# A change to a kernel

A Trainium2 kernel in raw Bass. Each change is traced through the code before it is run; then its result is given, and at the end why.

## The inputs

From the reference program:

~~~python
D_MODEL = 1024
BATCH = 1
SEQ = 256
DEPTH = 1
N_META = 16
RET_HEADS = 8
RET_QK_DIM = 128
RET_V_DIM = 128
RET_CHUNK = 128
ROPE_BASE = 10000.0
LRU_WIDTH = D_MODEL
LRU_BLOCKS = 4
LRU_BLOCK = LRU_WIDTH // LRU_BLOCKS
CONV_WIDTH = 4
LRU_C = 8.0
FFN_HIDDEN = ((8 * D_MODEL // 3 + 255) // 256) * 256
RET_QK = RET_HEADS * RET_QK_DIM
RET_V = RET_HEADS * RET_V_DIM
IN_COLS = 2 * RET_QK + 2 * RET_V + 2 * LRU_WIDTH + 2 * D_MODEL
NORM_EPS = 1e-6
CHUNK = 64
D_MIX = D_MODEL
D_MLSTM = D_MIX // 2
N_MLSTM_HEADS = 4
DH_MLSTM = D_MLSTM // N_MLSTM_HEADS
CONV_W = 4
D_GMLP = D_MIX - D_MLSTM
N_GMLP_GROUPS = 8
DG_GMLP = D_GMLP // N_GMLP_GROUPS
GMLP_BLOCK = 128
D_IN = 4 * D_MLSTM + 2 * N_MLSTM_HEADS + 2 * D_GMLP
N_EXPERT_GROUPS = 4
EXPERTS_PER_GROUP = 8
N_EXPERTS = N_EXPERT_GROUPS * EXPERTS_PER_GROUP
TOP_K = 2
D_FF_EXPERT = 512
MOE_BLOCK = 128
EPS = 1e-6
_drawn_inputs = setup_inputs
def setup_inputs(seed=0):
    out = dict(first_inputs(seed))
    for name, value in second_inputs(seed + 1).items():
        if name != "x":
            out[name + "_2"] = value
    return out
def setup_inputs(seed=0):
    import zlib
    import numpy as np
    out = dict(_drawn_inputs(seed))
    spreads = {}
    factors = {'lru_ba': 64.0,
     'lru_bx': 44.841,
     'b_igate_2': 64.0,
     'g_mlstm_out_2': 12.014,
     'g_gmlp_v_2': 49.28,
     'b_spatial_2': 64.0,
     'g_gmlp_out_2': 11.611,
     'b_router_group_2': 48.812,
     'b_router_expert_2': 24.703,
     'final_g_2': 8.382,
     'ffn_norm_w': 2.741,
     'norm2_g_2': 7.123}
    for name, (base, spread) in spreads.items():
        noise = np.random.default_rng([zlib.crc32(name.encode()), seed]).standard_normal(out[name].shape)
        drawn = base * np.exp(spread * noise) if base else spread * noise
        out[name] = __import__('jax').numpy.asarray(drawn.astype(out[name].dtype))
    for name, factor in factors.items():
        out[name] = (out[name] * factor).astype(out[name].dtype)
    return out
~~~

## The kernel

This version passes the check below. Parts that the changes do not touch are left out, as marked.

~~~python
from contextlib import ExitStack
import numpy as np
import concourse.bass as bass
from concourse import mybir
F32 = mybir.dt.float32
F32R = mybir.dt.float32r
ALU = mybir.AluOpType
ACT = mybir.ActivationFunctionType
AX = mybir.AxisListType
P = 128
D = 1024
KT = D // P
T = 256
NM = 16
TT = T + NM
# ... lines 16 to 31 left out
def tables():
    f = np.float32
    inv = (f(10000.0) ** (-np.arange(0, 128, 2, dtype=f) / f(128))).astype(f)
    ang = (np.arange(TT, dtype=f)[:, None] * inv[None, :]).astype(f)
    cos, sin = np.cos(ang).astype(f), np.sin(ang).astype(f)
    rot = np.zeros((P, 2, TT), f)
# ... lines 38 to 40 left out
    d = np.arange(TT)[None, :] - np.arange(P)[:, None]
# ... lines 42 to 65 left out
    return {
        "rot": rot.reshape(P, 2 * TT), "dec": dec.astype(f).reshape(P, H1 * TT),
# ... lines 68 to 121 left out
def build(nc, io, out):
    with ExitStack() as ctx:
# ... lines 124 to 128 left out
        R = sb("R", [P, NREG, RSZ])
        xm = R[0:NM, 3, 0:1024]
        RB = sb("RB", [P, TT])
# ... lines 132 to 140 left out
        with ExitStack() as cut:
# ... lines 142 to 144 left out
            ah, al = sbr("ah", [P, KT, TT]), sbr("al", [P, KT, TT])
# ... lines 146 to 160 left out
        def flat(v):
            return v.rearrange("p a b -> p (a b)")
# ... lines 163 to 168 left out
        square = flat(st[:, 2:4, :])
        lruT = R[:, 4, 0:8 * 275].rearrange("p (a b) -> p a b", a=8)
        rotC, rotS = st[:, 0, 0:TT], st[:, 1, 0:TT]
        vm = st[0:NM, 2:4, :].rearrange("p a b -> p (a b)")
        cT, rT, iT = reg(3, 8 * TT, 8), reg(8, 8 * TT, 8), reg(9, 8 * TT, 8)
        aT, tT = reg(4, 8 * TT, 8), reg(2, 8 * TT, 8)
        dec = reg(7)[:, 0:H1 * TT].rearrange("p (a b) -> p a b", a=H1)
        kT, qT, V = reg(1, 8 * TT, 8), reg(6, 2048, 8), reg(5, 2048, 2)
# ... lines 177 to 179 left out
        zf = iT[:, :, NM:TT]
# ... lines 181 to 197 left out
        XH = flat(al)[:, 0:2048].rearrange("p (a k q) -> p a k q", a=2, k=KT)
        XL = flat(bh).rearrange("p (a k q) -> p a k q", a=2, k=KT)
# ... lines 200 to 240 left out
        s_sa, s_sc, s_sqr = sem("scan_act"), sem("scan_dve"), sem("scan_sqrt")
# ... lines 242 to 433 left out
        def gpsimd(e):
# ... lines 435 to 445 left out
            for dst, src in (
                    (st[:, 0:2, 0:TT], io["rot"].rearrange("p (a b) -> p a b", a=2)),
# ... lines 448 to 457 left out
            e.dma_start(reg(7)[:, 0:H1 * TT], io["dec"]).then_inc(s_dec, 16)
# ... lines 459 to 493 left out
        def tensor(e):
# ... lines 495 to 519 left out
            def columns(name, q, x):
# ... lines 521 to 523 left out
                o = psum[b][:, at:at + TT - a]
# ... lines 525 to 527 left out
                for k in range(KT):
                    e.matmul(o, l[:, k, :], x[0][:, k, a:TT], start=k == 0, stop=False)
                    e.matmul(o, h[:, k, :], x[1][:, k, a:TT], start=False, stop=False)
                    t = e.matmul(o, h[:, k, :], x[0][:, k, a:TT], start=False, stop=k == KT - 1)
# ... lines 532 to 561 left out
            def lru_gates(k):
# ... lines 563 to 568 left out
                for x in range(2):
                    if k:
                        e.wait_ge(s_gate, 2 * (k - 1) + x + 1)
                    for c in range(2):
                        t = e.matmul(psum[6 + x][:, 0:TT], w_lru[:, x, g, c, j * P:(j + 1) * P], cT[:, 2 * g + c, :],
                                     start=c == 0, stop=c == 1)
                    t.then_inc(s_gm, 1)
            def scores(h):
# ... lines 577 to 583 left out
                e.matmul(psum[5][:, 0:128], kT[:, h, NM + P:TT], qT[:, h, P:2 * P], start=True, stop=True).then_inc(s_hs, 1)
# ... lines 585 to 667 left out
            def m_turn(half):
                e.wait_ge(s_m, 2 * half + 2)
                e.wait_ge(s_gl, 4)
                for g in range(2):
                    turn4((2, 5, 6, 7)[2 * half + g], GB, 4 * half + 2 * g).then_inc(s_mt, 1)
# ... lines 673 to 785 left out
            def ws_turn(half):
                e.wait_ge(s_spa, 16)
                if half == 0:
                    e.wait_ge(s_qc, 4)
                b = 6 + half
                for g in range(4):
                    t = turn(psum[b][:, g * P:(g + 1) * P], wsp[:, 4 * half + g, :], P)
# ... lines 793 to 816 left out
            def spatial(half):
                e.wait_ge(s_vn, 3)
                e.wait_ge(s_ws, 2)
                b = 6 + half
                for g in range(4 * half, 4 * half + 4):
# ... lines 822 to 824 left out
            def y_turn(half):
                if half:
# ... lines 827 to 831 left out
                for g in range(2):
                    turn4((2, 5)[g] if half else (6, 7)[g], Y, 4 * half + 2 * g).then_inc(s_yt, 1)
# ... lines 834 to 894 left out
            def experts(NQ):
                SEL, SELT, WCOL, XG, YH, YL, SW, HP, HT = expert_tiles()
# ... lines 897 to 1052 left out
            e.wait_ge(s_cf, 2)
            over = e.value_load(flag[0:1, 0:1], min_val=0, max_val=1)
            with e.If(over == 1):
                experts(PAIRS[0])
            with e.Else():
                experts(PAIRS[1])
        def expert_tiles():
            SW, WCOL = R[:, 3, 1536:2048].rearrange("p (i n) -> p i n", i=2), sml[:, 16:18]
            XG = [R[:, a, 0:2048].rearrange("p (k n) -> p k n", k=8) for a in (2, 5)]
            YH, YL = flat(bl)[:, 0:1024], flat(bl)[:, 1024:2048]
            HT = R[:, 3, 0:512].rearrange("p (k n) -> p k n", k=4)
            return sel2[:, :, :, :], selt[:, :, :], WCOL, XG, YH, YL, SW, tmpb[:, 0, :], HT
        def scalar(e):
            Copy = ACT.Copy
            def total(src, dst, m=P, w=D):
                return e.activation(square[0:m, 0:w], src, ACT.Square, accum_out=dst)
            state = [0]
            def hi():
                c = state[0]
                if c == len(pieces):
                    return
                state[0] += 1
                i, k, kn, n = pieces[c]
                if i == 0:
                    e.wait_ge(s_first[c], 16)
                elif c == PIECES[i][0]:
                    e.wait_ge(*ring_turn(i))
                if c >= NW:
                    e.wait_ge(s_mm, USED[c - NW])
                e.activation(cut_view(wh, c), ring_piece(c), Copy).then_inc(s_hi, 1)
            def two(g, dst, b, sem_in, sem_out):
                e.wait_ge(sem_in, g % 4 + 1)
                e.activation(dst, psum[b][:, :].rearrange("p (a b) -> p a b", a=2), Copy).then_inc(sem_out, 1)
            def norm_hi(k):
                e.wait_ge(s_nt, k + 1)
                e.activation(ah[:, k, :], psum[3 + k % 5][:, 0:TT], Copy, scale=pc("mix_norm_w", k)).then_inc(s_nh, 1)
            def x_hi(r, j0, b, dst, scale):
                e.wait_ge(s_nt, 8 * r + j0 + 2)
                for k in (j0, j0 + 1):
                    e.activation(dst[:, k, :], psum[b][:, (k - j0) * T:(k - j0 + 1) * T], Copy,
                                 scale=pc(scale, k)).then_inc(s_nh, 1)
            e.dma_start(prow[0][0:8, :], par_rows(first_cut[0])).then_inc(s_mix, 16)
            e.dma_start(desc, io["desc"]).then_inc(s_desc, 16)
            for name, page, at, n in cuts[0::2]:
                e.dma_start(prow[page][at:at + n, :], par_rows(name)).then_inc(s_par, 16)
            e.wait_ge(s_parT, 1)
            for k in range(4):
                norm_hi(k)
            for k in (4, 6):
                hi()
                norm_hi(k)
                norm_hi(k + 1)
            hi()
            for i in range(3):
                m = SPAN[i][1]
                if i:
                    e.wait_ge(s_sq, i)
                else:
                    e.wait_ge(s_xc[0], 48)
                    e.wait_ge(s_xc[1], 32)
                total(xm if i == 0 else X[:, i - 1, :], sml[0:m, i:i + 1], m).then_inc(s_sq, 1)
            def softplus(x):
                if x == 0:
                    e.wait_ge(s_spl, 1)
                    e.activation(tmp8, tmp8, ACT.Exp, scale=-1.0).then_inc(s_spa_, 1)
                else:
                    e.wait_ge(s_spl, 3)
                    e.activation(tmp8, tmp8, ACT.Ln).then_inc(s_spa_, 1)
            def lru_gates(k):
                for x, (o, bn) in enumerate(((rT, "lru_ba"), (iT, "lru_bx"))):
                    e.wait_ge(s_gm, 2 * k + x + 1)
                    e.activation(o[:, k, :], psum[6 + x][:, 0:TT], ACT.Sigmoid, bias=pc(bn, k)).then_inc(s_gate, 1)
            def v_out(c):
                for x, i in enumerate((1, 2, 0)):
                    m = SPAN[i][1]
                    e.wait_ge(s_mm, ACC[f"v{c}", i])
                    e.wait_ge(s_np, 3)
                    o = vm[:, c * 512:(c + 1) * 512] if i == 0 else V[:, i - 1, c * 512:(c + 1) * 512]
                    e.activation(o, psum[(3, 0)[c] + x][0:m, :], Copy, scale=sml[0:m, i:i + 1]).then_inc(s_ea, 1)
            def head_out(h):
# ... lines 1133 to 1139 stand in the diff
                    e.activation(st[:, i, 256:384], psum[b][:, i * P:(i + 1) * P], ACT.Square,
                                 accum_out=ssq[:, i, h:h + 1]).then_inc(s_hc, 1)
                e.activation(O[:, :, h * P:(h + 1) * P], psum[b][:, 0:2 * P].rearrange("p (a b) -> p a b", a=2),
                             Copy).then_inc(s_hc, 1)
            def gate_out(name, dst, c, func, scaled=False):
                b = PROJ[NAMES.index(name)][2]
                for i in (1, 2):
                    e.wait_ge(s_mm, ACC[name, i])
                    e.activation(dst[:, i - 1, c * 512:(c + 1) * 512], psum[b[i - 1]][:, :], func,
                                 scale=sml[:, i:i + 1] if scaled else 1.0).then_inc(s_ea, 1)
            def decays(half):
                e.wait_ge(s_gate, 8 * half + 8)
                e.wait_ge(s_conv, 32)
                e.wait_ge(s_spl, 6)
# ... lines 1154 to 1163 stand in the diff
            for q in range(4):
                if q >= 2:
                    softplus(q - 2)
                hi()
            for q in range(4):
                hi()
                lru_gates(2 * q)
                lru_gates(2 * q + 1)
                if q == 2:
                    decays(0)
            v_out(0)
            for q in range(4):
                hi()
                if q == 0:
                    decays(1)
                if q == 1:
                    roots(0)
                if q == 3:
                    roots(1)
            v_out(1)
            for q in range(16):
                hi()
# ... lines 1186 to 1192 stand in the diff
                if q >= 2:
                    head_out(q - 1)
            gate_out("gr1", GR, 1, ACT.Silu, True)
            for q in range(4):
                hi()
                if q in (1, 2):
                    head_out(q + 2)
            gate_out("gb0", GB, 0, ACT.Sigmoid, True)
            for q in range(4):
                hi()
                if q in (1, 2):
                    head_out(q + 4)
            gate_out("gb1", GB, 1, ACT.Sigmoid, True)
            def z_hi(k):
                e.wait_ge(s_zm, k + 1)
                e.activation(bh[:, k, :], zf[:, k, :], Copy).then_inc(s_zh, 1)
            def z_gelu(k):
                e.wait_ge(*OUT[f"lg{k // 4}", k % 4])
                e.activation(LG[:, k, :], LG[:, k, :], ACT.Gelu_apprx_tanh).then_inc(s_zg, 1)
            for k in range(KT):
                hi()
                if k == 0:
                    head_out(7)
                z_gelu(k)
                if k:
                    z_hi(k - 1)
            for q in range(4):
                hi()
                if q == 0:
                    z_hi(7)
            for q in range(4):
                hi()
            for q in range(4):
                if q == 1:
                    for g in range(4):
                        two(g, bh[:, 2 * g:2 * g + 2, :], (2, 5, 6, 7)[g], s_gt, s_gh)
                hi()
            e.wait_ge(s_ho, 8)
            gate_out("ga0", GA, 0, ACT.Sigmoid, True)
            for q in range(4):
                hi()
            gate_out("ga1", GA, 1, ACT.Sigmoid, True)
            for q in range(4):
                hi()
            for q in range(4):
                hi()
                if q == 2:
                    for g in range(2):
                        two(g, ah[:, 2 * g:2 * g + 2, 0:T], (2, 5, 6, 7)[g], s_mt, s_mh)
            for q in range(4):
                hi()
                if q == 0:
                    for g in range(2, 4):
                        two(g, ah[:, 2 * g:2 * g + 2, 0:T], (2, 5, 6, 7)[g], s_mt, s_mh)
            for q in range(4):
                hi()
                if q == 2:
                    x_hi(1, 0, 2, bh, "ffn_norm_w")
                    x_hi(1, 2, 5, bh, "ffn_norm_w")
            for i in (1, 2):
                e.wait_ge(*OUT["wo1", i])
                e.wait_ge(s_sq, 2 + i)
                total(X[:, i - 1, :], sml[:, i:i + 1]).then_inc(s_sq, 1)
            def hidden_hi(j):
                nk = (512 if j < 5 else 256) // P
                for i in (1, 2):
                    e.wait_ge(s_ft, 2 * j + i)
                    e.activation(ah[:, 4 * (j % 2):4 * (j % 2) + nk, (i - 1) * P:i * P],
                                 psum[1 + i][:, 0:nk * P].rearrange("p (a c) -> p a c", a=nk), Copy).then_inc(s_fh, 1)
            for j in range(7):
                n = 512 if j < 5 else 256
                if j < 6:
                    for q, _ in enumerate(pieces_of(f"g{j}")):
                        if j and q == 1:
                            hidden_hi(j - 1)
                        hi()
                        if j == 0 and q == 0:
                            x_hi(1, 4, 6, bh, "ffn_norm_w")
                            x_hi(1, 6, 7, bh, "ffn_norm_w")
                    if j == 0:
                        e.wait_ge(s_np, 4)
                    for i in (1, 2):
# ... lines 1275 to 1277 left out
                        e.activation(gates2(i)[:, 0:n], psum[i - 1][:, 0:n], ACT.Silu, scale=sml[:, i:i + 1]).then_inc(s_ea, 1)
# ... lines 1279 to 1296 left out
            for c in range(2):
# ... lines 1298 to 1307 left out
                e.activation(QK[:, 0, c * 512:(c + 1) * 512], psum[3 * c][:, :], Copy, scale=sml[:, 1:2]).then_inc(s_ea, 1)
            e.wait_ge(s_gif, 1)
            for i in range(2):
                t = e.activation(sml[:, 112 + 8 * i:120 + 8 * i], psum[2][:, 8 * i:8 * i + 8], Copy, scale=sml[:, 1 + i:2 + i])
# ... lines 1312 to 1316 left out
            e.activation(rows(2), rows(2), ACT.Exp, scale=-1.0).then_inc(s_ra, 1)
# ... lines 1318 to 1323 left out
            e.activation(rows(0), rows(0), ACT.Exp, scale=-1.0).then_inc(s_ra, 1)
# ... lines 1325 to 1330 left out
            e.activation(flat(cqT), flat(cqT), ACT.Silu).then_inc(s_cs, 1)
# ... lines 1332 to 1342 left out
            for i in (1, 2):
                e.wait_ge(s_mm, ACC["vm", i])
                e.activation(VE[:, i - 1, :, 0:128], psum[i - 1][:, :].rearrange("p (h d) -> p h d", h=4),
                             Copy, scale=sml[:, i:i + 1]).then_inc(s_ea, 1)
# ... lines 1347 to 1350 left out
            def y_hi(g, j0, b):
                e.wait_ge(s_yt, g + 1)
                for j in (j0, j0 + 1):
                    s_ = pc("g_mlstm_out_2", j) if j < 4 else pc("g_gmlp_out_2", j - 4)
                    t = e.activation(ah[:, j, 0:T], psum[b][:, (j - j0) * 256:(j - j0 + 1) * 256], Copy, scale=s_)
# ... lines 1356 to 1373 left out
            for i in range(2):
                e.activation(XH[:, i], X8[:, i], Copy, scale=sml[:, 1 + i:2 + i]).then_inc(s_xh, 1)
# ... lines 1376 to 1380 left out
            def experts(NQ):
                SEL, SELT, WCOL, XG, YH, YL, SW, HP, HT = expert_tiles()
                NG = NQ // 2
                def gather_out(g, kk):
# ... lines 1385 to 1387 left out
                    for k in (2 * kk, 2 * kk + 1):
                        t = e.activation(XG[g % 2][:, k, :], psum[2][:, (k % 2) * 256:(k % 2 + 1) * 256], Copy,
                                         scale=g2rows[:, k:k + 1])
                    t.then_inc(s_xga, 1)
                for p in range(NQ):
# ... lines 1393 to 1406 left out
                    for n in range(2):
                        e.wait_ge(s_ch, 6 * p + 5 + n if p == NQ - 1 else 6 * p + 6)
                        e.activation(YH[:, n * 512:(n + 1) * 512], psum[3 - n][:, :], Copy,
                                     scale=WCOL[:, p % 2:p % 2 + 1]).then_inc(s_ypa, 1)
# ... lines 1411 to 1421 left out
        def vector(e):
            mult, add, sub = ALU.mult, ALU.add, ALU.subtract
            state = [0]
            def lo():
                c = state[0]
                if c == len(pieces):
                    return
                state[0] += 1
                i, k, kn, n = pieces[c]
                e.wait_ge(s_hi, c + 1)
                e.tensor_tensor(cut_view(wl, c), ring_piece(c), cut_view(wh, c), sub).then_inc(s_lo, 1)
            def two(g, dst, src, b, sem_in, sem_out):
                e.wait_ge(sem_in, g + 1)
                e.tensor_tensor(dst, psum[b][:, :].rearrange("p (a b) -> p a b", a=2), src, sub).then_inc(sem_out, 1)
            def mean(v, n):
                return e.tensor_scalar(v, v, 1.0 / n, EPS, mult, add)
            def norm_lo(k):
                e.wait_ge(s_nh, k + 1)
                e.scalar_tensor_tensor(al[:, k, :], psum[3 + k % 5][:, 0:TT], pc("mix_norm_w", k), ah[:, k, :], mult,
                                       sub).then_inc(s_nl, 1)
            def x_lo(r, j0, b, scale):
                e.wait_ge(s_nh, 8 * r + j0 + 2)
                for k in (j0, j0 + 1):
                    e.scalar_tensor_tensor(bl[:, k, :], psum[b][:, (k - j0) * T:(k - j0 + 1) * T], pc(scale, k), bh[:, k, :],
                                           mult, sub).then_inc(s_nl, 1)
            e.wait_ge(s_part, 1)
            e.tensor_copy(par[:, 0:8], psum[7][:, 0:8]).then_inc(s_parT, 1)
            e.wait_ge(s_parT, 1)
            for k in range(4):
                norm_lo(k)
            for k in (4, 6):
                lo()
                norm_lo(k)
                norm_lo(k + 1)
            lo()
            for i in range(3):
                v = sml[0:SPAN[i][1], i:i + 1]
                e.wait_ge(s_sq, i + 1)
                mean(v, D).then_inc(s_nv, 1)
            e.memset(lruT[:, :, 0:3], 0.0).then_inc(s_lpad, 1)
            lam = par[:, col["lru_lambda"]:col["lru_lambda"] + 8]
            def parameters():
                e.wait_ge(s_part, 2)
                e.tensor_copy(par[:, 8:128 + n_page2], psum[7][:, 0:120 + n_page2]).then_inc(s_parT, 1)
                e.wait_ge(s_parT, 2)
                e.tensor_tensor(par[:, P + n_page2:P + n_page2 + 8], par[:, col["final_norm_w"]:col["final_norm_w"] + 8],
                                par[:, col["norm1_g_2"]:col["norm1_g_2"] + 8], mult).then_inc(s_parT, 1)
            def softplus(x):
                if x == 0:
                    e.scalar_tensor_tensor(tmp8, lam, -1.0, lam, mult, ALU.max).then_inc(s_spl, 1)
                if x == 1:
                    e.wait_ge(s_spa_, 1)
                    e.tensor_scalar(tmp8, tmp8, 1.0, None, add).then_inc(s_spl, 1)
                    e.tensor_scalar(ttt, lam, -1.0, 0.0, mult, ALU.max).then_inc(s_spl, 1)
                if x == 2:
                    e.wait_ge(s_spa_, 2)
                    e.wait_ge(s_spl, 3)
                    e.tensor_tensor(ttt, ttt, tmp8, add).then_inc(s_spl, 1)
                    e.wait_ge(s_spl, 4)
                    e.tensor_scalar(spl, ttt, 8.0, None, mult).then_inc(s_spl, 1)
                    e.tensor_scalar(nspl, ttt, -8.0, None, mult).then_inc(s_spl, 1)
            def scales_wide():
                e.wait_ge(s_np, 3)
                for i in range(3):
                    m = SPAN[i][1]
                    e.tensor_copy(tmpb[0:m, 0, i * P:(i + 1) * P], sml[0:m, i:i + 1].broadcast_to([m, P])).then_inc(s_rbc, 1)
            def scales_rows():
                e.wait_ge(s_rbt, 1)
                e.tensor_copy(RB[:, :], psum[6][:, 0:TT]).then_inc(s_rb, 1)
                e.wait_ge(s_rb, 1)
            def rot_scale():
                e.wait_ge(s_c, 144)
                for v in (rotC, rotS):
                    e.tensor_tensor(v, v, RB[:, :], mult).then_inc(s_rots, 1)
            def lin_out(k):
                n = f"lru{k // 4}"
                b = PROJ[NAMES.index(n)][2][k % 4]
                e.wait_ge(s_mm, ACC[n, k % 4])
                e.tensor_tensor(lruT[:, k, 3:275], psum[b][:, 0:TT], RB[:, :], mult).then_inc(s_ev, 1)
            def conv(k):
                e.wait_ge(*OUT[f"lru{k // 4}", k % 4])
                if k == 0:
                    e.wait_ge(s_lpad, 1)
                    e.wait_ge(s_parT, 2)
                    e.wait_ge(s_sq, 3)
                e.tensor_scalar(cT[:, k, :], lruT[:, k, 0:TT], pc("conv_w", k), pc("conv_b", k), mult, add).then_inc(s_conv, 1)
                for j in range(1, 4):
                    e.wait_ge(s_conv, 4 * k + j)
                    e.scalar_tensor_tensor(cT[:, k, :], lruT[:, k, j:j + TT], pc("conv_w", 8 * j + k), cT[:, k, :], mult,
                                           add).then_inc(s_conv, 1)
# ... lines 1512 to 1527 stand in the diff
            def scan5(k, after):
                e.wait_ge(s_sc, after)
                e.tensor_tensor_scan(iT[:, k, :], aT[:, k, :], iT[:, k, :], 0.0, mult, add).then_inc(s_sc, 1)
            def rotate(name, q):
                h = 4 * int(name[1]) + q
                b = PROJ[NAMES.index(name)][2][q]
                if name[0] == "q":
                    n, o = 2, qT[:, h - 1:h + 1, :]
                    x, w = (v.rearrange("p (h t) -> p h t", h=2) for v in (psum[b][:, :], tmpb[:, h // 2 % 2, :]))
                    c, s = (v[:, NM:TT].unsqueeze(1).broadcast_to([P, 2, T]) for v in (rotC, rotS))
                else:
                    o, x, w, c, s = kT[:, h, :], psum[b][:, 0:TT], tmpb[:, h % 2, 0:TT], rotC, rotS
                if name == "q0" and q == 1:
                    e.wait_ge(s_rots, 2)
                    e.wait_ge(s_gm, 16)
                e.wait_ge(s_mm, ACC[name, q])
                e.tensor_tensor(o, x, c, mult)
                e.tensor_tensor(w[0:64], x[64:P], s[64:P], mult)
                e.tensor_tensor(w[64:P], x[0:64], s[0:64], mult).then_inc(s_ev, 1)
                e.wait_ge(*OUT[name, q])
                e.tensor_tensor(o, o, w, add).then_inc(s_qk, 1)
            def decay(h):
                s = h % 2
                if h == 0:
                    e.wait_ge(s_dec, 16)
                e.wait_ge(s_hs, 2 * h + 1)
                if h >= 2:
                    e.wait_ge(s_ho, h - 1)
                e.tensor_tensor(st[0:NM, s, 0:256], psum[2][0:NM, 0:256], dec[0:NM, h, NM:TT], mult)
                e.tensor_tensor(tmpb[:, s, 0:256], psum[2][:, 256:512], dec[:, h, 0:256], mult)
                e.wait_ge(s_hs, 2 * h + 2)
                e.tensor_tensor(tmpb[:, s, 256:384], psum[5][:, 0:128], dec[:, h, 0:128], mult).then_inc(s_hd, 1)
            lo()
            scales_wide()
            lo()
            parameters()
            softplus(0)
            lo()
            scales_rows()
            lin_out(0)
            conv(0)
            lo()
            for k in range(1, 5):
                lin_out(k)
                conv(k)
                lo()
                if k >= 3:
                    softplus(k - 2)
            lin_out(5)
            conv(5)
            lo()
            lin_out(6)
            conv(6)
            lin_out(7)
            conv(7)
            lo()
            lo()
            rot_scale()
# ... lines 1586 to 1623 stand in the diff
            lo()
            lo()
            lo()
            decay(0)
            lo()
            decay(1)
            for q in range(4):
                lo()
                if q >= 2:
                    decay(q)
            for q in range(4):
                lo()
                if q in (1, 2):
                    decay(q + 3)
            for q in range(4):
                lo()
                if q in (1, 2):
                    decay(q + 5)
            def z_scale(k):
                n = f"lg{k // 4}"
                b = PROJ[NAMES.index(n)][2][k % 4]
                e.wait_ge(s_mm, ACC[n, k % 4])
                e.tensor_tensor(LG[:, k, :], psum[b][:, 0:T], RB[:, NM:TT], mult).then_inc(s_ev, 1)
# ... lines 1647 to 1653 stand in the diff
                e.tensor_tensor(bl[:, k, :], zf[:, k, :], bh[:, k, :], sub).then_inc(s_zl, 1)
            def o_norm(i):
                if i == 0:
                    e.wait_ge(s_hc, 24)
                    mean(sml[:, 48:64], 128).then_inc(s_on, 1)
                    e.wait_ge(s_op, 1)
                    for c in range(2):
                        e.wait_ge(*OUT[f"gr{c}", 2])
                o3 = O[:, i, :].rearrange("p (h d) -> p h d", h=8)
                e.tensor_tensor(o3, o3, ssq[:, i, :].unsqueeze(2).broadcast_to([P, 8, P]), mult).then_inc(s_og, 1)
                e.wait_ge(s_og, 2 * i + 1)
                e.tensor_tensor(GR[:, i, :], GR[:, i, :], O[:, i, :], mult).then_inc(s_og, 1)
            for k in range(KT):
                lo()
                z_scale(k)
                if k:
                    z_product(k - 1)
                if k > 1:
                    z_lo(k - 2)
            for q in range(4):
                lo()
                if q == 0:
                    z_product(7)
                    z_lo(6)
                if q == 1:
                    z_lo(7)
            o_norm(0)
            def lru_branch(c):
                for i in (1, 2):
                    v = GB[:, i - 1, c * 512:(c + 1) * 512]
                    e.wait_ge(*OUT[f"gb{c}", i])
                    e.wait_ge(s_mm, ACC[f"bl{c}", i])
                    b = PROJ[NAMES.index(f"bl{c}")][2][i - 1]
                    e.tensor_tensor(v, v, psum[b][:, :], mult).then_inc(s_ev, 1)
            lru_branch(0)
            lo()
            lo()
            o_norm(1)
            lo()
            lo()
            lru_branch(1)
            lo()
            for g in range(4):
                two(g, bl[:, 2 * g:2 * g + 2, :], bh[:, 2 * g:2 * g + 2, :], (2, 5, 6, 7)[g], s_gh, s_gl)
            for q in range(3):
                lo()
            for q in range(4):
                lo()
            def ret_branch(c):
                for i in (1, 2):
                    v, g = (y[:, i - 1, c * 512:(c + 1) * 512] for y in (GB, GA))
                    e.wait_ge(*OUT[f"ga{c}", i])
                    e.wait_ge(s_mm, ACC[f"br{c}", i])
                    e.tensor_tensor(g, g, psum[i - 1 + 3 * c][:, :], mult).then_inc(s_ev, 1)
                    e.wait_ge(*OUT[f"br{c}", i])
                    e.tensor_tensor(v, v, g, add).then_inc(s_m, 1)
            def residual(name, c):
                for i in (1, 2):
                    v = X[:, i - 1, c * 512:(c + 1) * 512]
                    e.wait_ge(s_mm, ACC[name, i])
                    e.tensor_tensor(v, v, psum[i - 1 + 3 * c][:, :], add).then_inc(s_ev, 1)
            for q in range(4):
                lo()
            ret_branch(0)
            for q in range(4):
                lo()
                if q == 2:
                    for g in range(2):
                        two(g, al[:, 2 * g:2 * g + 2, 0:T], ah[:, 2 * g:2 * g + 2, 0:T], (2, 5, 6, 7)[g], s_mh, s_ml)
            ret_branch(1)
            for q in range(4):
                lo()
                if q == 0:
                    for g in range(2, 4):
                        two(g, al[:, 2 * g:2 * g + 2, 0:T], ah[:, 2 * g:2 * g + 2, 0:T], (2, 5, 6, 7)[g], s_mh, s_ml)
            residual("wo0", 0)
            for q in range(4):
                lo()
                if q == 2:
                    x_lo(1, 0, 2, "ffn_norm_w")
# ... lines 1734 to 1851 left out
            def ws_mask(half):
                e.wait_ge(s_wt, half + 1)
                e.tensor_tensor(WS[:, 4 * half:4 * half + 4, :], psum[6 + half][:, :].rearrange("p (g t) -> p g t", g=4),
# ... lines 1855 to 1888 left out
            def m_scale(h):
# ... lines 1890 to 1898 left out
                e.reciprocal(dd, dd).then_inc(s_my, 1)
# ... lines 1900 to 1903 left out
            def gated(half):
                e.wait_ge(s_sp, half + 1)
                e.wait_ge(*OUT["ug", 2])
                for g in range(4 * half, 4 * half + 4):
                    e.scalar_tensor_tensor(Y[:, :, 512 + g * 64:512 + (g + 1) * 64],
                                           psum[6 + half][:, (g % 4) * P:(g % 4 + 1) * P].rearrange("p (n c) -> p n c", n=2),
                                           pc("b_spatial_2", g), UG[:, :, g * 64:(g + 1) * 64], add, mult).then_inc(s_gy, 1)
            def squares(half, sums, n, at):
                v = Y[:, :, 512 * half:512 * half + 512]
# ... lines 1913 to 1917 left out
            def normed(half, sums, n):
                g_ = 512 // n
                for i in range(2):
                    v = Y[:, i, 512 * half:512 * half + 512].rearrange("p (g c) -> p g c", g=g_)
# ... lines 1922 to 2046 left out
            SEL, SELT, WCOL, XG, YH, YL, SW, HP, HT = expert_tiles()
# ... lines 2048 to 2102 left out
            e.reciprocal(both(4), both(4)).then_inc(s_rw, 1)
            e.reciprocal(both(12), both(12)).then_inc(s_rw, 1)
# ... lines 2105 to 2191 left out
~~~

## The check

Each version is built for the chip and then run in the instruction-level simulator with its race detector on. The run must end, and the outputs must be finite and agree with the reference within bounds. A version can fail by a data race, a semaphore race, a deadlock, NaN or inf, wrong values, a read of memory that it has not written, or a refusal by the build. The simulator fills memory that was never written with NaN and refuses most reads of bytes that still belong to an earlier tile. The race detector takes semaphore waits and drains, with what follows from them, as order. Queue order serves between TensorE's matmuls and transposes, except in the row-tile case below; on another engine it does not order a compute instruction's write after an earlier compute instruction's read, whatever the distance. It also counts as data races, when nothing orders them, two engines on one PSUM bank and 32-partition quadrant, reads included; two matmuls from different row tiles of one tiling mode into one bank and quadrant; and two Pool instructions in which different Q7 cores both read or both write the same 16 partitions, the cores being counted from each operand's start partition. A wait on an engine's compute instruction covers its earlier compute instructions. Most reads of SBUF or PSUM bytes last written under another tensor's name are refused, padding included.

## Change 1, to the kernel above

~~~diff
--- before.py
+++ after.py
@@ -1133,7 +1133,7 @@
                 b = 6 + h % 2
                 e.wait_ge(s_ho, h + 1)
                 if h == 0:
-                    e.wait_ge(s_sc, 20)
+                    e.wait_ge(s_sc, 14)
                 for i in range(2):
                     if h:
                         e.wait_ge(s_hc, 3 * h)
@@ -1154,10 +1154,13 @@
                 for k in range(4 * half, 4 * half + 4):
                     e.activation(aT[:, k, :], rT[:, k, :], ACT.Exp, scale=nspl[:, k:k + 1]).then_inc(s_sa, 1)
                     e.activation(tT[:, k, :], rT[:, k, :], ACT.Tanh, scale=spl[:, k:k + 1]).then_inc(s_sa, 1)
+                e.wait_ge(s_sa, 9 * half + 8)
+                e.activation(flat(rT[:, 4 * half:4 * half + 4, :]), flat(aT[:, 4 * half:4 * half + 4, :]),
+                             ACT.Square).then_inc(s_sa, 1)
             def roots(half):
-                e.wait_ge(s_sc, 5 * half + 5)
-                e.activation(flat(tT[:, 4 * half:4 * half + 4, :]), flat(rT[:, 4 * half:4 * half + 4, :]), ACT.Sqrt,
-                             scale=2.0).then_inc(s_sqr, 1)
+                e.wait_ge(s_sc, 3 * half + 1)
+                e.activation(flat(tT[:, 4 * half:4 * half + 4, :]), flat(rT[:, 4 * half:4 * half + 4, :]),
+                             ACT.Sqrt).then_inc(s_sqr, 1)
             for q in range(4):
                 hi()
             e.wait_ge(s_parT, 3)
@@ -1186,7 +1189,7 @@
             for q in range(4):
                 hi()
             head_out(0)
-            e.wait_ge(s_sc, 20)
+            e.wait_ge(s_sc, 14)
             gate_out("gr0", GR, 0, ACT.Silu, True)
             for q in range(4):
                 hi()
@@ -1512,16 +1515,9 @@
             def half(v, h):
                 return v[:, 4 * h:4 * h + 4, :].rearrange("p a b -> p (a b)")
             def scan1(h):
-                e.wait_ge(s_sa, 8 * h + 8)
-                e.tensor_scalar(half(rT, h), half(tT, h), 1.0, None, add).then_inc(s_sc, 1)
+                e.wait_ge(s_sa, 9 * h + 9)
+                e.scalar_tensor_tensor(half(rT, h), half(rT, h), 1.0, half(tT, h), add, mult).then_inc(s_sc, 1)
                 e.tensor_tensor(half(iT, h), half(iT, h), half(cT, h), mult).then_inc(s_sc, 1)
-            def scan2(h, z, after):
-                v = half(rT, h)[:, z * 2 * TT:(z + 1) * 2 * TT]
-                e.wait_ge(s_sc, after)
-                e.reciprocal(v, v).then_inc(s_sc, 1)
-            def scan3(h, after):
-                e.wait_ge(s_sc, after)
-                e.tensor_tensor(half(rT, h), half(rT, h), half(tT, h), mult).then_inc(s_sc, 1)
             def scan4(h):
                 e.wait_ge(s_sqr, h + 1)
                 e.tensor_tensor(half(iT, h), half(iT, h), half(tT, h), mult).then_inc(s_sc, 1)
@@ -1586,38 +1582,32 @@
             lo()
             scan1(0)
             lo()
-            scan2(0, 0, 1)
-            scan2(0, 1, 1)
-            lo()
-            scan3(0, 4)
+            lo()
+            scan4(0)
             scan1(1)
             lo()
-            scan2(1, 0, 6)
-            scan2(1, 1, 6)
-            scan3(1, 9)
-            lo()
-            scan4(0)
-            lo()
-            scan5(0, 11)
-            scan5(1, 11)
+            scan5(0, 3)
+            scan5(1, 3)
+            lo()
+            scan5(2, 3)
+            scan5(3, 3)
+            lo()
+            scan4(1)
             lo()
             rotate("q0", 1)
             lo()
-            scan5(2, 11)
-            scan5(3, 11)
+            scan5(4, 10)
+            scan5(5, 10)
             lo()
             rotate("q0", 3)
             lo()
-            scan4(1)
+            scan5(6, 10)
+            scan5(7, 10)
             lo()
             rotate("q1", 1)
             lo()
-            scan5(4, 16)
-            scan5(5, 16)
             lo()
             rotate("q1", 3)
-            scan5(6, 16)
-            scan5(7, 16)
             for q in range(8):
                 lo()
                 rotate(f"k{q // 4}", q % 4)
@@ -1647,7 +1637,7 @@
             def z_product(k):
                 e.wait_ge(s_zg, k + 1)
                 if k == 0:
-                    e.wait_ge(s_sc, 20)
+                    e.wait_ge(s_sc, 14)
                 e.tensor_tensor(zf[:, k, :], LG[:, k, :], zf[:, k, :], mult).then_inc(s_zm, 1)
             def z_lo(k):
                 e.wait_ge(s_zh, k + 1)
~~~

### Trace

1. The diff, hunk by hunk.
 - `head_out`, h == 0: the s_sc threshold goes from 20 to 14.
 - `decays`: after the eight Exp/Tanh activations of a half it adds a wait on s_sa for `9 * half + 8`, then a Square from aT's half into rT's half with a ninth s_sa increment.
 - `roots`: the s_sc wait goes from 5*half+5 to 3*half+1, and the Sqrt loses its scale of 2.0.
 - Before `gate_out("gr0")`: 20 becomes 14.
 - `scan1`: s_sa threshold 9h+9; rT = (rT + 1) * tT in one instruction. The iT *= cT line stays. scan2 and scan3 disappear.
 - Vector sequence: scan4 and scan5 move earlier and scan5's thresholds become 3 and 10.
 - `z_product`, k == 0: 20 becomes 14.

2. Is the formula still the same? aT = exp(-s) and tT = tanh(s), with s = spl*r. The old value was 2t/(1+t) = 1 - exp(-2s). The new value is (exp(-2s) + 1)*tanh(s), also 1 - exp(-2s). The lost scale of 2.0 belongs to the old form. Values agree up to rounding, with every operand finite.

3. s_sa counts. `decays(0)` makes 8 increments, the Square waits for 8 and makes 9. `decays(1)` makes 10 to 17, its Square waits for 9+8 = 17 and makes 18. The Square overwrites rT, which Exp and Tanh read on the same queue; the wait for 8 (17) orders that, and also aT's write before the read. `scan1` waits for 9 and 18, so rT, tT and aT are complete for each half.

4. s_sc counts in Vector order.
 - scan1(0): 1 for the rT product, 2 for `half(iT) * half(cT)`.
 - scan4(0): 3.
 - scan1(1): 4 and 5.
 - scan5(0..3): 6 to 9.
 - scan4(1): 10.
 - scan5(4..7): 11 to 14.

 The total of 14 matches the three changed waits. scan5(k, 3) follows scan4(0), and scan5(k, 10) follows scan4(1). roots(0) waits for 1 and roots(1) for 4: exactly the two rT products. Whether an omitted line also waits on s_sc or s_sa cannot be seen.

5. Can it deadlock? Piece numbers, counted from 0: Scalar runs hi 0–2, then 3–6 before `e.wait_ge(s_parT, 3)`, 7–10 with softplus, and 11–14 with `lru_gates`; `decays(0)` comes after hi 13. Then v_out(0), hi 15, decays(1), hi 16, roots(0), hi 17, hi 18, roots(1), v_out(1), hi 19. Vector runs lo 0–2, 3–6, 7–10, 11, 12, 13, then lo 14, scan1(0), lo 15, lo 16, scan4(0), scan1(1), lo 17, scan5(0), scan5(1), lo 18, scan5(2), scan5(3), lo 19, scan4(1). roots(0) needs scan1(0), which needs only hi 14 and decays(0). scan4(0) needs hi 16 and roots(0). lo 17 needs hi 17, which follows roots(0). roots(1) needs s_sc 4, which needs decays(1), already issued. No cycle appears in these lines, and the rotate calls keep their place among the lo calls.

6. tT: roots(0) overwrites tT half 0, read by the product of increment 1. The wait for 1 covers that. roots reads rT, written by that same instruction. Both halves are ordered here.

7. iT half 0: is the multiply by cT (increment 2) ordered before scan4(0)? scan1(0) reads and writes `half(iT, 0)`; scan4(0) reads and writes the same bytes on the same Vector queue. The only wait in scan4 is `e.wait_ge(s_sqr, h + 1)`. That follows roots(0), which followed s_sc >= 1. Increment 1 belongs to the instruction before the iT multiply, so a wait on it covers that instruction and earlier ones, not the multiply. Previously roots(0) waited for 5 (1, 2 from scan1, 3 and 4 from the reciprocals, 5 from scan3), and so it covered increment 2. That coverage is removed with the threshold.

8. Can another chain cover it? Between the two, Vector waits only for s_hi 16 and 17 in lo 15 and lo 16. hi 15 and hi 16 wait on `s_mm, USED[c - NW]`, that is on use of piece 15-NW and 16-NW. Piece 15's lo is the first one after scan1(0), so only NW = 1 would bring the chain past the multiply. NW is in an omitted line, but a rotating set of wh slots, one per piece, implies more than one. v_out(0) waits for a projection done before hi 15, thus with pieces at most 14, whose lo precedes scan1(0). decays(1) waits for gates, conv and softplus, all earlier. Nothing printed reaches increment 2.

9. Is the queue itself enough? No: on Vector the queue does not order a write after an earlier read at any distance, and scan4(0) writes iT that the multiply read. The Trainium skill's VectorE page adds that the per-instruction DRAIN is no data-visibility fence and that a same-engine read after write needs a semaphore. The two lo subtractions between would probably make the data right on silicon, but they are not a semaphore wait or a drain instruction.

10. Half 1, for contrast: scan4(1) follows s_sqr 2, hence s_sc >= 4, and the iT multiply of half 1 is increment 5. But lo 19 waits for hi 19, which follows v_out(1), and lo 17 and 18 come after scan1(1). Whether that chain covers half 1 cannot be told here, since the tensor lines are left out. Half 0 has no such chain.

11. Operands: scalar_tensor_tensor has an immediate 1.0 and two SBUF tensors starting at partition 0; Square and Sqrt work SBUF to SBUF. All are legal and write no new bytes.

12. Weighing: arithmetic, counts and cycle freedom hold. The unordered pair on iT half 0, multiply against scan4(0), does not depend on timing, since no wait joins them. The forecast is that the race detector reports it first, with an unseen NW of 1 the main doubt.

Verdict before the run: it fails with a data race (chance of passing: 8 in 100).

### Result

The version failed with a data race.

~~~text
RaceCondition: Single-core race (core 0)
READ(R) without proper synchronization with prior op WRITE(R) which is DVE instruction #84, but this READ is only synchronized with DVE instructions through #83.
Prior Instruction I-4153 : DVE TensorTensor out=[dt.float32@R_set+19800:[[22000, 128], [1, 1088]]] in=[dt.float32@R_set+19800:[[22000, 128], [1, 1088]], dt.float32@R_set+6600:[[22000, 128], [1, 1088]]] op=AluOpType.mult  update:S[scan_dve]++1
Current Instruction I-4159 : DVE TensorTensor wait:S[scan_sqrt]>=1 out=[dt.float32@R_set+19800:[[22000, 128], [1, 1088]]] in=[dt.float32@R_set+19800:[[22000, 128], [1, 1088]], dt.float32@R_set+4400:[[22000, 128], [1, 1088]]] op=AluOpType.mult  update:S[scan_dve]++1
~~~

## Trying a fix

Step 7 found this fault: I-4153 (DVE #84) is the `iT` multiply, I-4159 is `scan4(0)`, and `S[scan_sqrt]>=1` reaches only #83. `scan4` must itself wait for the multiply's `s_sc` count, 2 or 5, leaving `roots` untouched and removing half 1's dependence on unseen lines.

~~~diff
--- before.py
+++ after.py
@@ -1521,4 +1521,5 @@
             def scan4(h):
                 e.wait_ge(s_sqr, h + 1)
+                e.wait_ge(s_sc, 3 * h + 2)
                 e.tensor_tensor(half(iT, h), half(iT, h), half(tT, h), mult).then_inc(s_sc, 1)
             def scan5(k, after):
~~~

`scan1(0)` makes counts 1 and 2, `scan4(0)` 3, and `scan1(1)` 4 and 5, so `3 * h + 2` names the `iT` multiply of each half. Both are issued earlier on Vector, so the wait adds no cycle, and no increment changes the total of 14. The remaining risk is a second fault in left-out lines, such as a wait still keyed to the old `s_sc` or `s_sa` counts; the printed waits all agree, which makes a pass likely. Chance of passing: 88 in 100.

The patched version passed the check.

The run confirms that the wait for 2 in `scan4(0)` closes the reported pair and hides no second failure in the simulator; the patched version was not run on a chip. The patch cures the fault and keeps the whole change. Its wait for 5 was not tested alone and may repeat order that left-out lines already give. `roots` waiting for `3 * half + 2` would also serve, but would hold the Sqrt behind the `iT` multiply.

## Why change 1 failed

In the kernel before the change, `roots(0)` waited for 5, the count after `scan3(0, 4)`, so `s_sqr` also vouched for the `iT` multiply at count 2. The rule that decides the case is in the check's message and on the Trainium skill's VectorE page: a same-engine read after write is not made safe by the queue or the DRAIN.

On a chip harm is unlikely (not run): two `lo()` subtractions stand between, and that page reports that one intervening DVE op removed the stale reads it measured.

The trace in hindsight. Step 7 decided it, and steps 8 and 9 closed the escapes. Step 8 rested on the omitted value of NW; the message settles that no chain reached increment 2. Step 9 quotes the write-after-read rule first, while the reported pair is the read after write it names next. Step 10's chain for half 1 rested on left-out tensor lines and stays unsettled, since the patched version adds a wait for 5 there as well. That version's pass bears out steps 2, 4 and 5 in the simulator: acceptable values, a reachable total of 14 and no deadlock.

To carry over. When intermediate steps are removed and a semaphore threshold lowered to match, list every earlier instruction the old count covered, and check that each later instruction that reads or overwrites what it wrote, or overwrites what it read, is still ordered after it. On the Vector queue that takes a wait that reaches it, or a drain.
